# A change to a kernel

A Trainium2 kernel in raw Bass for eight cores. Each change is traced through the code before it is run; then its result is given, and at the end why.

## The inputs

From the reference program:

~~~python
D_MODEL = 2048
BATCH = 1
SEQ = 16384
DEPTH = 1
HEAD_DIM = 128
HEADS_PER_GROUP = 8
DILATION_GROUPS = ((128, 1), (512, 4), (2048, 16))
N_GROUPS = len(DILATION_GROUPS)
N_QKV_HEADS = N_GROUPS * HEADS_PER_GROUP
ATTN_QKV_WIDTH = N_QKV_HEADS * HEAD_DIM
ATTN_OUT_WIDTH = HEADS_PER_GROUP * HEAD_DIM
ROT_DIM = HEAD_DIM // 4
ROPE_THETA = 500000.0
CONV_WIDTH = D_MODEL
CONV_K = 3
EPS = 1e-6
SPLIT_SIZES = (ATTN_QKV_WIDTH, ATTN_QKV_WIDTH, ATTN_QKV_WIDTH, ATTN_OUT_WIDTH,
               CONV_WIDTH, CONV_WIDTH, CONV_WIDTH, CONV_WIDTH,
               D_MODEL, D_MODEL)
PROJ_WIDTH = sum(SPLIT_SIZES)
SPLIT_POINTS = tuple(int(s) for s in np.cumsum(SPLIT_SIZES)[:-1])
NEG_INF = -1e30
kernel_name = "hybrid_dilated_attn_shortconv_gated_merge"
def setup_inputs(seed: int = 0) -> dict:
    key = jax.random.key(seed)
    ks = jax.random.split(key, 13)
    f32 = jnp.float32
    x = jax.random.normal(ks[0], (BATCH, SEQ, D_MODEL), f32)
    c = jax.random.normal(ks[1], (BATCH, D_MODEL), f32)
    offset = jax.random.randint(ks[2], (BATCH, 1), 0, 1024, dtype=jnp.int32)
    positions = (jnp.arange(SEQ, dtype=jnp.int32)[None, :] + offset).astype(jnp.int32)
    g_pre = 1.0 + 0.05 * jax.random.normal(ks[3], (DEPTH, D_MODEL), f32)
    w_ada = 0.5 * D_MODEL ** -0.5 * jax.random.normal(ks[4], (DEPTH, D_MODEL, 3 * D_MODEL), f32)
    b_ada = 0.02 * jax.random.normal(ks[5], (DEPTH, 3 * D_MODEL), f32)
    w_in = D_MODEL ** -0.5 * jax.random.normal(ks[6], (DEPTH, D_MODEL, PROJ_WIDTH), f32)
    conv_w = CONV_K ** -0.5 * jax.random.normal(ks[7], (DEPTH, CONV_K, CONV_WIDTH), f32)
    w_attn_o = ATTN_OUT_WIDTH ** -0.5 * jax.random.normal(ks[8], (DEPTH, ATTN_OUT_WIDTH, D_MODEL), f32)
    w_conv_o = CONV_WIDTH ** -0.5 * jax.random.normal(ks[9], (DEPTH, CONV_WIDTH, D_MODEL), f32)
    w_o = D_MODEL ** -0.5 * jax.random.normal(ks[10], (DEPTH, D_MODEL, D_MODEL), f32)
    g_post = 1.0 + 0.05 * jax.random.normal(ks[11], (DEPTH, D_MODEL), f32)
    return {"x": x, "c": c, "positions": positions, "g_pre": g_pre, "w_ada": w_ada,
            "b_ada": b_ada, "w_in": w_in, "conv_w": conv_w, "w_attn_o": w_attn_o,
            "w_conv_o": w_conv_o, "w_o": w_o, "g_post": g_post}
~~~

## The kernel

This version passes the check below. Parts that the changes do not touch are left out, as marked.

~~~python
from contextlib import ExitStack
import numpy as np
import concourse.bass as bass
import concourse.mybir as mybir
from concourse.bass_utils import run_bass_kernel_spmd
F32 = mybir.dt.float32
BF16 = mybir.dt.bfloat16
I32 = mybir.dt.int32
U8 = mybir.dt.uint8
AF = mybir.ActivationFunctionType
ALU = mybir.AluOpType
AX = mybir.AxisListType.X
ESZ = {F32: 4, BF16: 2, I32: 4, U8: 1}
NCORES = 8
D = 2048
SEQ = 16384
TOK = SEQ // NCORES
HALO = 2048
KC = D // 128
EPS = 1e-6
CELL = 256
KB = 1024
SBUF_BYTES = 207 * KB
CF_GPRE = 0
CF_BADA = 16
CF_C = 48
CF_CONVW = 64
CF_INVF = 112
CF_ONE = 113
CF_HV = 114
CF_EPS = 115
NCF = 116
GEN = (0, 1, 2, 3)
HIB = (4, 5, 6, 7)
ALLB = (0, 1, 2, 3, 4, 5, 6, 7)
SBK = (4, 5)
PTB = 6
OBK = 7
GROUPS = (1, 0, 2)
HG = (128, 512, 2048)
B_Q, B_K, B_V, B_Z, B_CV, B_GA, B_GC, B_CO, B_WO = 0, 24, 48, 72, 80, 144, 160, 176, 192
NBLK = 208
ALLQ = 96
SCALE = float(128 ** -0.5)
def weight_units():
    us = []
    for base in (B_K, B_V):
        us += [[base + 16 + 4 * a + j for j in range(4)] for a in range(2)]
    for g in GROUPS:
        for base in (B_V, B_K, B_Q):
            us += [[base + 8 * g + 4 * a + j for j in range(4)] for a in range(2)]
    for hf in range(2):
        for c in range(16):
            us.append([B_CV + 4 * c + j for j in range(4)])
            if c in (13, 14):
                us.append([B_Z + 4 * (c - 13) + j for j in range(4)])
        for f in range(16):
            us.append([("ao", f), B_GA + f, B_CO + f, B_GC + f])
    for n in range(4):
        us.append([B_WO + 4 * n + j for j in range(4)])
    return us
UNITS = weight_units()
NU = len(UNITS)
def unit_slot(u):
    if u < 4:
        return (0, 4, 8, 16)[u]
    if u >= NU - 2:
        return 8 + 4 * (u - (NU - 2))
    return 4 * (u % 2)
# ... lines 70 to 84 left out
    def put(self, k, **kw):
        self.items.append(dict(k=k, **kw))
    def use(self, pool):
        if isinstance(pool, int):
            b = pool
        else:
            i = self.rr.get(pool, 0)
            self.rr[pool] = (i + 1) % len(pool)
            b = pool[i]
        self.n_use += 1
        prev, self.bank_use[b] = self.bank_use[b], self.n_use
        return b, self.n_use, prev
    def ring(self, name, size):
        n = self.ring_n.get(name, 0)
        self.ring_n[name] = n + 1
        return n % size, n, (n - size if n >= size else None)
    def at(self, n, fn):
        self.events.setdefault(n, []).append(fn)
    def sub_tick(self):
        for fn in self.events.pop(self.tick_n, ()):
            fn()
        self.tick_n += 1
    def next_unit(self, first):
        u = self.u
        self.u += 1
        assert UNITS[u][0] == first, (u, UNITS[u], first)
        return u
    def weights(self, u, j):
        self.put("w", u=u, j=j)
    def used(self, u, j, last):
        self.block_used[u, j] = last
        if u in (2, 3):
            return
        nxt = u + 4 if u < 2 else u + 2
        if nxt < NU - 2:
            self.weights(nxt, j)
    def att_tick(self):
        for x in self.later:
            x[0] -= 1
        while self.later and self.later[0][0] <= 0:
            self.later.pop(0)[1]()
        i, m = divmod(self.apos, 3)
        if m == 0:
            if i < len(self.quads):
                ui, b = self.quads[i]
                self.put("scores", i=i, ui=ui, b=b, ps=[self.use(SBK[0]), self.use(SBK[1])])
            elif i < ALLQ:
                return
        elif m == 1:
            if 0 <= i - 2 < ALLQ:
                ui, b = self.quads[i - 2]
                self.put("av", i=i - 2, ui=ui, b=b, ps=self.use(OBK))
            if i < ALLQ:
                ui, b = self.quads[i]
                if ui % 8 < 7 and b == 1:
                    self.put("att_load", ui=ui + 1)
        elif 0 <= i - 1 < ALLQ:
            self.put("turn", i=i - 1, ps=self.use(PTB))
            if i < ALLQ:
                ui, b = self.quads[i]
                if ui % 8 < 7 and b == 2:
                    self.put("att_perm", ui=ui + 1)
        if i <= ALLQ + 1:
            self.apos += 1
def group_of(ui):
    return GROUPS[ui // 8], ui % 8
def x_buf(k):
    if k >= 16 or k % 4 < 2:
        return k % 2
    return k % 4 if k < 4 else 2 + k % 4
def x_before(k):
    return next((n for n in range(k - 1, -1, -1) if x_buf(n) == x_buf(k)), None)
def cond_part(n):
    if n < 16:
        return (n,), 2048, 2048
    h, m = divmod(n - 16, 8)
    return (2 * m, 2 * m + 1), 1024 * h, 1024
def make_order():
    o = Order()
    o.put("x", n=0)
    o.put("x", n=1)
# ... lines 166 to 195 left out
    ps = o.use(7)
    o.put("tr", T=0, p=7, ps=ps)
    o.put("ev", T=0, p=7, ps=ps)
    def prep(T, p):
        ps = o.use(HIB)
        o.put("tr", T=T, p=p, ps=ps)
        o.put("ev", T=T, p=p, ps=ps)
    def norm(k):
        o.put("norm", n=k)
        for k2 in range(k + 1, 32):
            if x_before(k2) == k:
                o.put("x", n=k2)
# ... lines 208 to 213 left out
        o.at(n0, lambda T=T: o.put("pos_h", T=T))
        o.at(n1, lambda T=T: o.put("tab_h", T=T))
# ... lines 216 to 220 left out
    for T, keys in ((0, True), (1, True), (0, False), (1, False), (2, True), (2, False), (3, True), (3, False)):
# ... lines 222 to 232 left out
        else:
            for ch in range(2):
                for s in range(4):
# ... lines 236 to 240 left out
                    o.sub_tick()
    def gate(i):
        if i == 0:
            o.put("gate_first")
            o.put("gate_load", kc=0)
        elif i < KC:
            o.put("gate_load", kc=i)
            o.put("gate_mul", kc=i - 1)
        elif i == KC:
            o.put("gate_mul", kc=KC - 1)
            o.put("gate_bias")
        elif i < KC + 5:
            o.put("gate_row", n=i - KC - 1, ps=o.use(HIB))
        else:
            o.put("gate_store")
    for i in range(KC + 6):
        o.at(94 + 2 * i, lambda i=i: gate(i))
    def own_tick():
        o.sub_tick()
        o.att_tick()
    def enqueue(gi):
        for h in range(8):
            for b in range(4):
                o.quads.append((8 * gi + h, b))
    for gi, g in enumerate(GROUPS):
        hn = (128, 512, 0)[g]
        for ch in range(2):
# ... lines 268 to 309 left out
    def conv(hf, c):
        u = o.next_unit(B_CV + 4 * c)
        zt, o.side = o.side, []
        def zstep():
            if zt:
                o.put("a_turn", ps=o.use(HIB), **zt.pop(0))
        halves = 3 if hf == 0 else 2
        for j in range(2):
            for x in range(halves):
                ps = o.use(GEN)
                o.put("feat", what="cc" if j == 0 else "cx", hf=hf, c=c, x=x, u=u, j=j, ps=ps, n=342 if hf == 0 else 512)
                if j == 0:
                    zstep()
                if hf == 1 or x != 1:
                    o.att_tick()
# ... lines 325 to 331 left out
                    zstep()
                o.att_tick()
            o.used(u, j, ps[1])
    def zunit(hf, ch):
        u = o.next_unit(B_Z + 4 * ch)
        late = []
        for s in range(2):
            o.put("o_load", hf=hf, ch=ch, s=s)
        for s in range(8):
            if s + 2 < 8:
                o.put("o_load", hf=hf, ch=ch, s=s + 2)
            T, s4 = divmod(8 * hf + s, 4)
            ps = o.use(GEN)
            o.put("tokm", what="z", T=4 + T, s=s4, u=u, ps=ps, hf=hf, ch=ch, zs=s)
            if len(late) >= 3:
                o.put("a_turn", ps=o.use(HIB), **late.pop(0))
            late.append(dict(hf=hf, ch=ch, s=s))
            o.att_tick()
        for j in range(4):
            o.used(u, j, ps[1])
        o.side += late
# ... lines 353 to 370 left out
    for hf in range(2):
# ... lines 372 to 404 left out
    def __init__(self, e, sem, sems, notes):
        self.e, self.sem, self.sems, self.notes = e, sem, sems, notes
        self.n = 0
        self.seen = {}
    def wait_ge(self, sem, value):
        if value > self.seen.get(sem, 0):
            self.seen[sem] = value
            self.e.wait_ge(self.sems[sem], value)
    def tick(self, *names):
        self.n += 1
        for name in names:
            self.notes[name] = (self.sem, self.n)
        return self.sems[self.sem], 1
    def own(self):
        return self.sem, self.n
class Transfers(Queue):
    def __init__(self, e, sems, notes, landed):
        Queue.__init__(self, e, None, sems, notes)
        self.landed = landed
    def land(self, sem, *names):
        self.landed[sem] = self.landed.get(sem, 0) + 16
        for name in names:
            self.notes[name] = (sem, self.landed[sem])
        return self.sems[sem], 16
class FirstPass(dict):
    def __missing__(self, name):
        return None, 0
def build(at):
    nc = bass.Bass("TRN2", target_bir_lowering=False)
    xin = nc.dram_tensor("xin", [HALO + TOK, D], F32, kind="ExternalInput").ap()
    pos_d = nc.dram_tensor("pos32", [128, HALO + TOK], I32, kind="ExternalInput").ap()
    cf_d = nc.dram_tensor("cstf", [128, NCF], F32, kind="ExternalInput").ap()
    id_d = nc.dram_tensor("ident", [128, 128], F32, kind="ExternalInput").ap()
    mk_d = nc.dram_tensor("masks", [128, 1024], F32, kind="ExternalInput").ap()
    bg_d = nc.dram_tensor("bgate", [1, D], F32, kind="ExternalInput").ap()
    gp_d = nc.dram_tensor("gpost", [128, D], F32, kind="ExternalInput").ap()
    wada_d = nc.dram_tensor("wada", [KC, 128, 3 * D], F32, kind="ExternalInput").ap()
    w_d = nc.dram_tensor("wblk", [NBLK, 128, KC * 128], F32, kind="ExternalInput").ap()
    wao_d = nc.dram_tensor("wao", [16, 128, 8 * 128], F32, kind="ExternalInput").ap()
    out_d = nc.dram_tensor("out", [TOK, D], F32, kind="ExternalOutput").ap()
    q_d = [nc.dram_tensor("qs%d" % g, [1024, TOK], BF16).ap() for g in range(3)]
    k_d = [nc.dram_tensor("ks%d" % g, [1024, TOK], BF16).ap() for g in range(3)]
    kh_d = [nc.dram_tensor("kh%d" % g, [1024, HG[g]], BF16).ap() for g in range(3)]
    v_d = [nc.dram_tensor("vs%d" % g, [TOK, 1024], BF16).ap() for g in range(3)]
    vh_d = [nc.dram_tensor("vh%d" % g, [HG[g], 1024], BF16).ap() for g in range(3)]
    o_d = [nc.dram_tensor("os%d" % g, [TOK, 1024], F32).ap() for g in range(3)]
    md_d = [nc.dram_tensor("md%d" % g, [TOK, 16], F32).ap() for g in range(3)]
    gg_d = nc.dram_tensor("ggs", [128, D], F32).ap()
    o = make_order()
    ORDER = o.items
    notes = {}
    landed = {}
    with ExitStack() as st:
        arena = st.enter_context(nc.sbuf_tensor("arena", [128, SBUF_BYTES], U8))
        PS = [st.enter_context(nc.psum_tensor("pb%d" % i, [128, 512], F32))[0:128, :] for i in range(8)]
        PSB = [p.bitcast(BF16) for p in PS]
        sems = {}
        def sem(name):
            sems[name] = st.enter_context(nc.semaphore("s_" + name))
        for name in ("pe_done", "act_done", "dve_done"):
            sem(name)
        for name in ("cf", "ident", "mask", "gpost", "bgate", "gg_out", "gg_in", "kh", "md_out", "md_in"):
            sem(name)
        for name, n in (("xt", 6), ("wada", 6), ("gw", 2), ("pos_h", 2), ("pos_o", 4), ("w", 20), ("kst1", 6), ("kst2", 3), ("kst3", 3), ("vst", 3),
                        ("qk", 2), ("v", 2), ("ost", 2), ("o_in", 3), ("res", 2), ("y", 6)):
            for i in range(n):
                sem("%s%d" % (name, i))
        def sb(lo, shape, dtype, parts=128):
            n = int(np.prod(shape)) * ESZ[dtype]
            assert lo + n <= SBUF_BYTES
            ap = arena[0:parts, lo:lo + n]
            if dtype != U8:
                ap = ap.bitcast(dtype)
            if len(shape) == 2:
                ap = ap.rearrange("p (a b) -> p a b", a=shape[0])
            elif len(shape) == 3:
                ap = ap.rearrange("p (a b c) -> p a b c", a=shape[0], b=shape[1])
            return ap
        class Region:
            def __init__(self, lo, end):
                self.p, self.end = lo, end
            def buf(self, shape, dtype, parts=128):
                lo = (self.p + CELL - 1) // CELL * CELL
                self.p = lo + int(np.prod(shape)) * ESZ[dtype]
                assert self.p <= self.end, "region overflow by %d" % (self.p - self.end)
                return sb(lo, shape, dtype, parts)
        rs = Region(0, 5 * KB)
        cf = rs.buf([NCF], F32)
        identB = rs.buf([128], BF16)
# ... lines 494 to 500 left out
        E0 = HT0 + 16 * KB
# ... lines 502 to 504 left out
        MI0 = GC0 + 32 * KB
        HX = sb(E0, [KC, 1026], BF16)
        O0, O3 = sb(HT0, [KC, 512], BF16), sb(O3B, [KC, 512], BF16)
        H3b = sb(GC0 + 16 * KB, [KC, 512], BF16)
        H = [O0, HX[:, :, 514:1026], O0, H3b, HX[:, :, 2:514], HX[:, :, 514:1026], O0, O3]
# ... lines 510 to 533 left out
        ost = [ra.buf([4, 128], F32) for _ in range(2)]
# ... lines 535 to 550 left out
        aT_lo = CV0 - 16 * KB
# ... lines 552 to 557 left out
        sg = [sb(CV0 + 2 * KB * i, [512], F32) for i in range(4)]
        gcT = sb(GC0, [KC, 1024], BF16)
        mT = [sb(MI0, [KC, 1024], BF16), sb(E0, [KC, 1024], BF16)]
        def mix_bufs(lo, end):
            r = Region(lo, end)
            return dict(o=[[r.buf([512], F32) for _ in range(3)] for _ in range(3)], sz=[r.buf([512], F32) for _ in range(3)],
                        a=[r.buf([512], BF16) for _ in range(4)], md=r.buf([3, 8, 16], F32), w=r.buf([3, 8, 8], F32), m=r.buf([8, 8], F32),
                        e=r.buf([3, 8, 8], F32))
        CB = [mix_bufs(MI0, aT_lo), mix_bufs(E0, E0 + 32 * KB)]
        ry = Region(MI0 + 32 * KB, SBUF_BYTES)
        yb = [sb(x, [D], F32) for x in (HT0, HT0 + 8 * KB, O3B, O3B + 8 * KB)] + [ry.buf([D], F32) for _ in range(2)]
        xo = [ry.buf([D], F32) for _ in range(2)]
        gg = ry.buf([D], F32)
        ssp = ry.buf([16, 4], F32)
        sst = [ry.buf([4], F32) for _ in range(2)]
        junk = ry.buf([512], BF16)
        def perm(g, T, dst):
            if g == 0:
                return dst[:, 512 * T:512 * T + 512], (lambda ap: ap)
            if g == 1:
                return dst[:, 512 * T:512 * T + 512].rearrange("p (r j) -> p r j", r=4), (lambda ap: ap.rearrange("p (j r) -> p r j", r=4))
            return (dst.rearrange("p (r i) -> p r i", r=16)[:, :, 32 * T:32 * T + 32], lambda ap: ap.rearrange("p (i r) -> p r i", r=16))
        def near_perm(g, dst):
            if g == 1:
                return dst.rearrange("p (r j) -> p r j", r=4), (lambda ap: ap.rearrange("p (j r) -> p r j", r=4))
            return dst[:, 0:HG[g]], (lambda ap: ap)
        def prev_of(g, t):
            if g == 0:
                return ("H", 0) if t == 0 else ("O", t - 1)
            if g == 1:
                return ("H", t) if t < 4 else ("O", t - 4)
            return ("H", t)
        def kv_views(ui, g, t):
            B = ua[ui % 2]
            kH = B["kH"] if g == 2 else khs[ui % 2]
            vH = B["vH"] if g == 2 else vhs[ui % 2]
            w, pt = prev_of(g, t)
            kp = (kH if w == "H" else B["kO"])[:, 128 * pt:128 * pt + 128]
            vp = (vH if w == "H" else B["vO"])[:, pt, :]
            return kp, vp, B["kO"][:, 128 * t:128 * t + 128], B["vO"][:, t, :], w == "H"
        def o_before(hf, ch, s):
            if s >= 3:
                return hf, ch, s - 3
            return (hf, 0, (6, 7, 5)[s]) if ch == 1 else None
        def tensor_program(e):
            q = Queue(e, "pe_done", sems, notes)
            def bank(ps):
                if ps[2] is not None:
                    q.wait_ge(*at["free", ps[2]])
                return PS[ps[0]]
            def tile_ready(T):
                q.wait_ge(*at["ev", T, 6])
                q.wait_ge(*at["ev", T, 7])
            for it in ORDER:
                k = it["k"]
                if k == "mod_sum":
# ... lines 614 to 616 left out
                    if h:
                        q.wait_ge(*at["free", "mod %d" % (h - 1)])
                    for i in ((range(16, 32), range(8), range(8, 16))[h]):
                        ins = e.matmul(PS[7][:, i:i + 1], lhsT=acc[:, 128 * i:128 * i + 128], rhs=cf[:, CF_ONE:CF_ONE + 1], start=True, stop=True)
                    ins.then_inc(*q.tick(("mod_sum", h)))
                elif k == "tr":
                    T, p, ps = it["T"], it["p"], it["ps"]
# ... lines 624 to 632 left out
                elif k == "feat":
# ... lines 634 to 666 left out
                    for kc in range(nk):
                        if what == "halo_k" and it["T"] == 0:
                            q.wait_ge(*at["ev", 0, kc // 2])
                        ins = e.matmul(pv, lhsT=wb[:, kc, :], rhs=rhs[:, kc, :], start=(kc == 0), stop=(kc == nk - 1))
                    ins.then_inc(*q.tick(*names))
                elif k == "tokm":
                    what, u, ps = it["what"], it["u"], it["ps"]
# ... lines 674 to 681 left out
                        if what == "halo_v" and s == 3:
                            names.append(("halo_v", it["T"], it["ch"]))
                    pv = bank(ps)
                    for kc in range(KC):
                        q.wait_ge(*at["w", u, kc // 4])
                        ins = e.matmul(pv, lhsT=lhs[:, kc, 128 * s:128 * s + 128], rhs=slotT[unit_slot(u) + kc // 4][:, kc % 4, :],
                                       start=(kc == 0), stop=(kc == KC - 1))
                    ins.then_inc(*q.tick(*names))
                elif k == "scores":
                    i, ui, b = it["i"], it["ui"], it["b"]
                    g, h = group_of(ui)
                    q.wait_ge(*at["qk", ui])
                    if g == 2:
                        q.wait_ge(*at["perm", ui])
                    for t4 in range(4):
# ... lines 697 to 705 left out
                        if t4 % 2 == 1:
                            ins.then_inc(*q.tick(("grp", ps[1]), ("scores", i)))
                elif k == "turn":
                    i, ps = it["i"], it["ps"]
# ... lines 710 to 716 left out
                elif k == "av":
# ... lines 718 to 722 left out
                    for t4 in range(4):
                        _, vp, _, vc, _ = kv_views(ui, g, 4 * b + t4)
                        for x, vv in enumerate((vp, vc)):
                            c0 = (t4 * 2 + x) * 128
                            ins = e.matmul(pv[:, 128 * t4:128 * t4 + 128], lhsT=ptb[i % 2][:, c0:c0 + 128], rhs=vv, start=(x == 0), stop=(x == 1))
                    ins.then_inc(*q.tick(("grp", ps[1]), ("av", i)))
                elif k == "gate_row":
                    n, ps = it["n"], it["ps"]
# ... lines 731 to 734 left out
                elif k == "a_turn":
                    hf, ch, s, ps = it["hf"], it["ch"], it["s"], it["ps"]
                    bank(ps)
                    q.wait_ge(*at["a", hf, ch, s])
                    for x in range(4):
                        ins = e.transpose(out=PSB[ps[0]][:, 128 * x:128 * x + 128], in_=CB[hf]["a"][s % 4][:, 128 * x:128 * x + 128], identity=identB)
                    ins.then_inc(*q.tick(("grp", ps[1]), ("a_turn", hf, ch, s)))
        def scalar_program(e):
            q = Queue(e, "act_done", sems, notes)
            def full(ps):
                q.wait_ge(*at["grp", ps[1]])
                return PS[ps[0]]
            for it in ORDER:
                k = it["k"]
                if k == "norm":
# ... lines 750 to 756 left out
                    elif T == 1:
                        q.wait_ge(*at["norm", kk - 4])
                    e.activation(out=xh_, in_=x_, func=AF.Square, accum_out=s_[:, 0:1]).then_inc(*q.tick())
                    q.wait_ge(*at["cf"])
                    q.wait_ge(*q.own())
                    e.activation(out=s_[:, 2:3], in_=s_[:, 0:1], func=AF.Sqrt, scale=1.0 / D, bias=cf[:, CF_EPS:CF_EPS + 1]).then_inc(*q.tick(("rms", kk)))
                elif k in ("tab_h", "tab_o"):
                    T = it["T"]
# ... lines 765 to 781 left out
                elif k == "feat":
# ... lines 783 to 807 left out
                    elif what == "cc":
# ... lines 809 to 819 left out
                        dst = ccf[:, 342 * x:342 * x + 342] if hf == 0 else ccs[x]
                        e.copy(out=dst, in_=pv[:, 0:n]).then_inc(*q.tick(("free", ps[1]), ("cc", hf, c, x)))
                    elif what == "zc":
                        hf, c, x = it["hf"], it["c"], it["x"]
                        pv = full(ps)
                        q.wait_ge(*at["cx", hf, c, 2 if hf == 0 else 1])
                        e.activation(out=ccs[x], in_=pv, func=AF.Silu).then_inc(*q.tick(("free", ps[1]), ("zc", hf, c, x)))
                    elif what in ("ga", "gc"):
                        hf, f, x = it["hf"], it["f"], it["x"]
# ... lines 829 to 831 left out
                        else:
                            q.wait_ge(*at["merged", hf, f - 1, x])
                        e.activation(out=sg[x if what == "ga" else 2 + x], in_=pv, func=AF.Sigmoid).then_inc(*q.tick(("free", ps[1]), (what + "_sig", hf, f, x)))
                elif k == "tokm":
                    what, ps = it["what"], it["ps"]
                    pv = full(ps)
                    if what in ("halo_v", "near_v", "own_v"):
                        if it["st"][2] is not None:
                            q.wait_ge(*at["stored", "vst", it["st"][2]])
                        e.copy(out=vst[it["st"][0]], in_=pv).then_inc(*q.tick(("free", ps[1]), ("staged", "vst", it["st"][1])))
                    elif what == "z":
                        hf, ch, s = it["hf"], it["ch"], it["zs"]
                        if o_before(hf, ch, s):
                            q.wait_ge(*at[("a",) + o_before(hf, ch, s)])
                        e.activation(out=CB[hf]["sz"][s % 3], in_=pv, func=AF.Silu).then_inc(*q.tick(("free", ps[1]), ("z_silu", hf, ch, s)))
                    else:
                        t, n = it["t"], it["n"]
                        if t >= 6:
                            q.wait_ge(*at["out", t - 6])
                        elif n == 0:
                            q.wait_ge(*at["md", 2])
                        e.copy(out=yb[t % 6][:, 512 * n:512 * n + 512], in_=pv).then_inc(*q.tick())
                        if t or n:
                            q.wait_ge(*squared)
                        e.activation(out=junk, in_=pv, func=AF.Square, accum_out=ssp[:, t, n:n + 1]).then_inc(*q.tick(("free", ps[1]), ("sq", t, n)))
                        squared = q.own()
                elif k == "scores":
                    i, ui, b = it["i"], it["ui"], it["b"]
# ... lines 860 to 863 left out
                    else:
                        q.wait_ge(*at["gg"])
                    for t4 in range(4):
                        e.activation(out=prb[(i % 2) * 4 + t4], in_=smb[t4 // 2][:, (t4 % 2) * 256:(t4 % 2) * 256 + 256], func=AF.Exp, scale=SCALE,
                                     bias=negm[i % 2][:, t4:t4 + 1], accum_out=md_sb[g][:, 4 * b + t4, h, 1:2]).then_inc(*q.tick(("exp", i, t4)))
                elif k == "av":
                    i, ps = it["i"], it["ps"]
                    pv = full(ps)
                    if i >= 2:
                        q.wait_ge(*at["ost", i - 2])
                    e.copy(out=ost[i % 2], in_=pv.rearrange("p (t d) -> p t d", t=4)).then_inc(*q.tick(("free", ps[1]), ("o", i)))
                elif k == "att_perm" and group_of(it["ui"])[0] == 2:
                    ui = it["ui"]
# ... lines 877 to 897 left out
        def vector_program(e):
            q = Queue(e, "dve_done", sems, notes)
            def full(ps):
                q.wait_ge(*at["grp", ps[1]])
                return PS[ps[0]]
            def tt(out, a, b, op, *names):
                e.tensor_tensor(out=out, in0=a, in1=b, op=op).then_inc(*q.tick(*names))
# ... lines 905 to 922 left out
            for it in ORDER:
# ... lines 924 to 956 left out
                elif k in ("tab_h", "tab_o"):
                    T = it["T"]
# ... lines 959 to 961 left out
                    MAGIC = 12582912.0
                    C1 = 6.28125
                    C2 = float(np.float32(2.0 * np.pi - 6.28125))
                    PI_LO = 3.1415925
# ... lines 966 to 999 left out
                elif k == "feat":
                    what, ps = it["what"], it["ps"]
                    if what == "halo_k" and it["pair"]:
                        T = it["T"]
# ... lines 1004 to 1077 left out
                    elif what == "gc":
# ... lines 1079 to 1084 left out
                        if f == 0:
                            q.wait_ge(*at["a_turn", hf, 1, 7])
                        tt(mT[hf][:, f, 512 * x:512 * x + 512], sg[x], sg[2 + x], ALU.add, ("merged", hf, f, x))
                elif k == "taps":
                    hf, c = it["hf"], it["c"]
                    cw = CF_CONVW + 3 * c
                    q.wait_ge(*q.own())
                    e.tensor_scalar(out=ubuf, in0=pbuf[:, 2:1026], scalar1=cf[:, cw + 2:cw + 3], scalar2=None, op0=ALU.mult).then_inc(*q.tick())
                    for x in (1, 0):
                        q.wait_ge(*q.own())
                        e.scalar_tensor_tensor(out=ubuf, in0=pbuf[:, x:x + 1024], scalar=cf[:, cw + x:cw + x + 1], in1=ubuf,
                                               op0=ALU.mult, op1=ALU.add).then_inc(*q.tick(("taps", hf, c)))
                    pbuf_read = q.own()
                elif k == "tokm" and it["what"] == "z":
                    hf, ch, s = it["hf"], it["ch"], it["zs"]
                    C = CB[hf]
                    ob = C["o"][s % 3]
                    q.wait_ge(*at["o_in", hf, ch, s])
                    q.wait_ge(*at["mixed", hf])
                    for g in range(3):
# ... lines 1105 to 1109 left out
                        tt(ob[0], ob[0], ob[g], ALU.add)
                    q.wait_ge(*q.own())
                    q.wait_ge(*at["z_silu", hf, ch, s])
                    if ch or s >= 4:
                        q.wait_ge(*at["a_turn", hf, ch if s >= 4 else 0, (s - 4) % 8])
                    tt(C["a"][s % 4], ob[0], C["sz"][s % 3], ALU.mult, ("a", hf, ch, s))
                elif k == "mix":
                    hf = it["hf"]
                    C = CB[hf]
# ... lines 1119 to 1121 left out
                    M = C["m"]
# ... lines 1123 to 1162 left out
                elif k == "turn":
                    i, ps = it["i"], it["ps"]
                    full(ps)
                    if i >= 2:
                        q.wait_ge(*at["av", i - 2])
                    e.tensor_copy(out=ptb[i % 2], in_=PSB[ps[0]]).then_inc(*q.tick(("free", ps[1]), ("turned", i)))
                elif k == "gate_mul":
                    kc = it["kc"]
                    q.wait_ge(*at["gw", kc])
                    if kc == 0:
                        q.wait_ge(*at["tr", 6, 7])
                        e.tensor_scalar(out=gacc, in0=gw[0], scalar1=cf[:, CF_C:CF_C + 1], scalar2=None, op0=ALU.mult).then_inc(*q.tick(("gate_mul", kc)))
                    else:
                        q.wait_ge(*q.own())
                        e.scalar_tensor_tensor(out=gacc, in0=gw[kc % 2], scalar=cf[:, CF_C + kc:CF_C + kc + 1], in1=gacc, op0=ALU.mult, op1=ALU.add).then_inc(*q.tick(("gate_mul", kc)))
                elif k == "gate_bias":
                    q.wait_ge(*q.own())
# ... lines 1180 to 1186 left out
                elif k == "fin":
                    t = it["t"]
                    sb_, y = sst[t % 2], yb[t % 6]
                    q.wait_ge(*at["sq", t, 3])
                    e.reduce_sum(out=sb_[:, 0:1], in_=ssp[:, t, :], axis=AX).then_inc(*q.tick(("sum_sq", t)))
                    q.wait_ge(*at["out_rms", t])
                    e.reciprocal(out=sb_[:, 2:3], in_=sb_[:, 1:2]).then_inc(*q.tick())
                    q.wait_ge(*at["gg_in"])
                    q.wait_ge(*q.own())
                    e.scalar_tensor_tensor(out=y, in0=y, scalar=sb_[:, 2:3], in1=gg, op0=ALU.mult, op1=ALU.mult).then_inc(*q.tick())
                    q.wait_ge(*at["res", t])
                    q.wait_ge(*q.own())
                    tt(y, y, xo[t % 2], ALU.add, ("fin", t))
        def gpsimd_program(e):
            q = Transfers(e, sems, notes, landed)
            e.dma_start(out=identB, in_=id_d).then_inc(*q.land("ident", ("ident")))
            e.dma_start(out=msk, in_=mk_d).then_inc(*q.land("mask", ("mask")))
            for it in ORDER:
                k = it["k"]
                if k == "pos_h":
                    T = it["T"]
                    if T >= 2:
                        q.wait_ge(*at["rope_h", T - 2])
                    e.dma_start(out=tabH[T % 2][1], in_=pos_d[:, 512 * T:512 * T + 512]).then_inc(*q.land("pos_h%d" % (T % 2), ("pos", "tab_h", T)))
                elif k == "pos_o":
                    T = it["T"]
                    q.wait_ge(*at["halo_v", 3, 0])
                    e.dma_start(out=sinO[:, 512 * T:512 * T + 512], in_=pos_d[:, HALO + 512 * T:HALO + 512 * T + 512]).then_inc(*q.land("pos_o%d" % T, ("pos", "tab_o", T)))
                elif k == "w":
                    u, j = it["u"], it["j"]
                    s = unit_slot(u) + j
                    if u < 4:
                        q.wait_ge(*at["wada", 30])
                        if u == 3:
                            q.wait_ge(*at["cond", 28 if j == 0 else 29])
                    elif u < 6:
                        q.wait_ge(*at["grp", o.block_used[u - 4, j]])
                    elif u < NU - 2:
                        q.wait_ge(*at["grp", o.block_used[u - 2, j]])
                    else:
                        q.wait_ge(*at["yc", 1, 15, 1])
                    b = UNITS[u][j]
                    if isinstance(b, tuple):
                        e.dma_start(out=slotF[s][:, 0:8, :], in_=wao_d[b[1]].rearrange("p (a b) -> p a b", a=8)).then_inc(*q.land("w%d" % s, ("w", u, j)))
                    else:
                        e.dma_start(out=slotF[s], in_=w_d[b].rearrange("p (a b) -> p a b", a=KC)).then_inc(*q.land("w%d" % s, ("w", u, j)))
        def sync_program(e):
            q = Transfers(e, sems, notes, landed)
            e.dma_start(out=cf, in_=cf_d).then_inc(*q.land("cf", ("cf")))
            for it in ORDER:
# ... lines 1237 to 1356 left out
                elif k == "gate_store":
                    q.wait_ge(*at["gate", 3])
                    e.dma_start(out=gg_d, in_=gpb).then_inc(*q.land("gg_out", ("gg")))
                elif k == "mix":
                    hf = it["hf"]
                    if hf == 0:
                        q.wait_ge(*at["av", 95])
                        q.wait_ge(*at["ost", 94])
                        q.wait_ge(*at["ost", 95])
                    else:
                        q.wait_ge(*at["gc", 0, 15, 1])
                    q.wait_ge(*at["md", 2])
                    for g in range(3):
                        e.dma_start(out=CB[hf]["md"][:, g, :, :], in_=md_d[g].rearrange("(n p) c -> p n c", p=128)[:, 8 * hf:8 * hf + 8, :]).then_inc(
                            *q.land("md_in", ("md_in", hf)))
                elif k == "o_load":
                    hf, ch, s = it["hf"], it["ch"], it["s"]
                    n = 8 * hf + s
                    if o_before(hf, ch, s):
                        q.wait_ge(*at[("a",) + o_before(hf, ch, s)])
                    for g in range(3):
                        e.dma_start(out=CB[hf]["o"][s % 3][g], in_=o_d[g][128 * n:128 * n + 128, 512 * ch:512 * ch + 512]).then_inc(
                            *q.land("o_in%d" % (s % 3), ("o_in", hf, ch, s)))
                elif k == "gg_load":
                    q.wait_ge(*at["merged", 1, 15, 1])
                    e.dma_start(out=gg, in_=gg_d).then_inc(*q.land("gg_in", ("gg_in")))
                elif k == "res":
                    t = it["t"]
                    r = HALO + 128 * t
                    if t >= 2:
                        q.wait_ge(*at["fin", t - 2])
                    e.dma_start(out=xo[t % 2], in_=xin[r:r + 128, :]).then_inc(*q.land("res%d" % (t % 2), ("res", t)))
                elif k == "fin":
                    t = it["t"]
                    q.wait_ge(*at["fin", t])
                    e.dma_start(out=out_d[128 * t:128 * t + 128, :], in_=yb[t % 6]).then_inc(*q.land("y%d" % (t % 6), ("out", t)))
            for t in range(10, 16):
                q.wait_ge(*at["out", t])
        with nc.Block() as block:
# ... lines 1396 to 1401 left out
def build_program():
    return build(build(FirstPass())[1])[0]
def _fblocks(w, kc):
    K, N = w.shape
    nb = N // 128
    a = w.reshape(kc, 128, nb, 128)
    return np.ascontiguousarray(a.transpose(2, 1, 0, 3)).reshape(nb, 128, kc * 128)
def _tblocks(w):
    K, N = w.shape
    a = w.reshape(4, 4, 128, N // 512, 512)
    return np.ascontiguousarray(a.transpose(3, 0, 2, 1, 4)).reshape(N // 512 * 4, 128, 2048)
_PROG = {}
def kernel(x, c, positions, g_pre, w_ada, b_ada, w_in, conv_w, w_attn_o, w_conv_o, w_o, g_post):
# ... lines 1415 to 1444 left out
    def colT(v, n):
        return np.asarray(v, f32).reshape(n, 128).T
# ... lines 1447 to 1450 left out
    NEG = f32(-1e30)
# ... lines 1452 to 1455 left out
    for core in range(NCORES):
# ... lines 1457 to 1471 left out
        cstf[:, CF_INVF] = np.tile(inv_freq, 8)
# ... lines 1473 to 1484 left out
    res = run_bass_kernel_spmd(_PROG["nc"], in_maps, core_ids=list(range(NCORES)))
# ... lines 1486 to 1488 left out
~~~

## The check

Each version is built for the chip and then run in the instruction-level simulator with its race detector on. The run must end, and the outputs must be finite and agree with the reference within bounds. A version can fail by a data race, a semaphore race, a deadlock, NaN or inf, wrong values, a read of memory that it has not written, or a refusal by the build. The simulator fills memory that was never written with NaN and refuses most reads of bytes that still belong to an earlier tile.

## Change 1, to the kernel above

~~~diff
--- before.py
+++ after.py
@@ -61,6 +61,8 @@
     return us
 UNITS = weight_units()
 NU = len(UNITS)
+O_RING = (5, 3)
+A_RING = (6, 4)
 def unit_slot(u):
     if u < 4:
         return (0, 4, 8, 16)[u]
@@ -159,6 +161,9 @@
         return (n,), 2048, 2048
     h, m = divmod(n - 16, 8)
     return (2 * m, 2 * m + 1), 1024 * h, 1024
+def fin_parts(t):
+    n = 4 if t == TOK // 128 - 1 else 1
+    return [(D // n * i, D // n * i + D // n) for i in range(n)]
 def make_order():
     o = Order()
     o.put("x", n=0)
@@ -254,7 +259,7 @@
         else:
             o.put("gate_store")
     for i in range(KC + 6):
-        o.at(94 + 2 * i, lambda i=i: gate(i))
+        o.at(94 + 2 * i + (4 if i > KC else 0), lambda i=i: gate(i))
     def own_tick():
         o.sub_tick()
         o.att_tick()
@@ -318,7 +323,7 @@
             for x in range(halves):
                 ps = o.use(GEN)
                 o.put("feat", what="cc" if j == 0 else "cx", hf=hf, c=c, x=x, u=u, j=j, ps=ps, n=342 if hf == 0 else 512)
-                if j == 0:
+                if j == 1:
                     zstep()
                 if hf == 1 or x != 1:
                     o.att_tick()
@@ -332,18 +337,20 @@
                     zstep()
                 o.att_tick()
             o.used(u, j, ps[1])
+        assert not zt
     def zunit(hf, ch):
         u = o.next_unit(B_Z + 4 * ch)
         late = []
-        for s in range(2):
+        ahead = O_RING[hf] - 1
+        for s in range(ahead):
             o.put("o_load", hf=hf, ch=ch, s=s)
         for s in range(8):
-            if s + 2 < 8:
-                o.put("o_load", hf=hf, ch=ch, s=s + 2)
+            if s + ahead < 8:
+                o.put("o_load", hf=hf, ch=ch, s=s + ahead)
             T, s4 = divmod(8 * hf + s, 4)
             ps = o.use(GEN)
             o.put("tokm", what="z", T=4 + T, s=s4, u=u, ps=ps, hf=hf, ch=ch, zs=s)
-            if len(late) >= 3:
+            if len(late) >= A_RING[hf] - 1 - (hf == 0):
                 o.put("a_turn", ps=o.use(HIB), **late.pop(0))
             late.append(dict(hf=hf, ch=ch, s=s))
             o.att_tick()
@@ -466,7 +473,7 @@
         for name in ("cf", "ident", "mask", "gpost", "bgate", "gg_out", "gg_in", "kh", "md_out", "md_in"):
             sem(name)
         for name, n in (("xt", 6), ("wada", 6), ("gw", 2), ("pos_h", 2), ("pos_o", 4), ("w", 20), ("kst1", 6), ("kst2", 3), ("kst3", 3), ("vst", 3),
-                        ("qk", 2), ("v", 2), ("ost", 2), ("o_in", 3), ("res", 2), ("y", 6)):
+                        ("qk", 2), ("v", 2), ("ost", 2), ("o_in", 5), ("res", 2), ("y", 6)):
             for i in range(n):
                 sem("%s%d" % (name, i))
         def sb(lo, shape, dtype, parts=128):
@@ -558,12 +565,12 @@
         sg = [sb(CV0 + 2 * KB * i, [512], F32) for i in range(4)]
         gcT = sb(GC0, [KC, 1024], BF16)
         mT = [sb(MI0, [KC, 1024], BF16), sb(E0, [KC, 1024], BF16)]
-        def mix_bufs(lo, end):
+        def mix_bufs(hf, lo, end):
             r = Region(lo, end)
-            return dict(o=[[r.buf([512], F32) for _ in range(3)] for _ in range(3)], sz=[r.buf([512], F32) for _ in range(3)],
-                        a=[r.buf([512], BF16) for _ in range(4)], md=r.buf([3, 8, 16], F32), w=r.buf([3, 8, 8], F32), m=r.buf([8, 8], F32),
+            return dict(o=[[r.buf([512], F32) for _ in range(3)] for _ in range(O_RING[hf])], sz=[r.buf([512], F32) for _ in range(3)],
+                        a=[r.buf([512], BF16) for _ in range(A_RING[hf])], md=r.buf([3, 8, 16], F32), w=r.buf([3, 8, 8], F32), m=r.buf([8, 8], F32),
                         e=r.buf([3, 8, 8], F32))
-        CB = [mix_bufs(MI0, aT_lo), mix_bufs(E0, E0 + 32 * KB)]
+        CB = [mix_bufs(0, MI0, aT_lo), mix_bufs(1, E0, E0 + 32 * KB)]
         ry = Region(MI0 + 32 * KB, SBUF_BYTES)
         yb = [sb(x, [D], F32) for x in (HT0, HT0 + 8 * KB, O3B, O3B + 8 * KB)] + [ry.buf([D], F32) for _ in range(2)]
         xo = [ry.buf([D], F32) for _ in range(2)]
@@ -595,15 +602,17 @@
             kp = (kH if w == "H" else B["kO"])[:, 128 * pt:128 * pt + 128]
             vp = (vH if w == "H" else B["vO"])[:, pt, :]
             return kp, vp, B["kO"][:, 128 * t:128 * t + 128], B["vO"][:, t, :], w == "H"
-        def o_before(hf, ch, s):
-            if s >= 3:
-                return hf, ch, s - 3
-            return (hf, 0, (6, 7, 5)[s]) if ch == 1 else None
+        def a_step(hf, ch, s, ring):
+            n = 8 * ch + s - ring
+            return (hf, n // 8, n % 8) if n >= 0 else None
         def tensor_program(e):
             q = Queue(e, "pe_done", sems, notes)
+            outs = set()
             def bank(ps):
                 if ps[2] is not None:
                     q.wait_ge(*at["free", ps[2]])
+                    if ps[2] in outs:
+                        q.wait_ge(*at["scaled", ps[2]])
                 return PS[ps[0]]
             def tile_ready(T):
                 q.wait_ge(*at["ev", T, 6])
@@ -682,6 +691,8 @@
                         if what == "halo_v" and s == 3:
                             names.append(("halo_v", it["T"], it["ch"]))
                     pv = bank(ps)
+                    if what == "out":
+                        outs.add(ps[1])
                     for kc in range(KC):
                         q.wait_ge(*at["w", u, kc // 4])
                         ins = e.matmul(pv, lhsT=lhs[:, kc, 128 * s:128 * s + 128], rhs=slotT[unit_slot(u) + kc // 4][:, kc % 4, :],
@@ -737,7 +748,7 @@
                     bank(ps)
                     q.wait_ge(*at["a", hf, ch, s])
                     for x in range(4):
-                        ins = e.transpose(out=PSB[ps[0]][:, 128 * x:128 * x + 128], in_=CB[hf]["a"][s % 4][:, 128 * x:128 * x + 128], identity=identB)
+                        ins = e.transpose(out=PSB[ps[0]][:, 128 * x:128 * x + 128], in_=CB[hf]["a"][(8 * ch + s) % A_RING[hf]][:, 128 * x:128 * x + 128], identity=identB)
                     ins.then_inc(*q.tick(("grp", ps[1]), ("a_turn", hf, ch, s)))
         def scalar_program(e):
             q = Queue(e, "act_done", sems, notes)
@@ -841,16 +852,13 @@
                         e.copy(out=vst[it["st"][0]], in_=pv).then_inc(*q.tick(("free", ps[1]), ("staged", "vst", it["st"][1])))
                     elif what == "z":
                         hf, ch, s = it["hf"], it["ch"], it["zs"]
-                        if o_before(hf, ch, s):
-                            q.wait_ge(*at[("a",) + o_before(hf, ch, s)])
-                        e.activation(out=CB[hf]["sz"][s % 3], in_=pv, func=AF.Silu).then_inc(*q.tick(("free", ps[1]), ("z_silu", hf, ch, s)))
+                        if a_step(hf, ch, s, 3):
+                            q.wait_ge(*at[("a",) + a_step(hf, ch, s, 3)])
+                        e.activation(out=CB[hf]["sz"][(8 * ch + s) % 3], in_=pv, func=AF.Silu).then_inc(*q.tick(("free", ps[1]), ("z_silu", hf, ch, s)))
                     else:
                         t, n = it["t"], it["n"]
-                        if t >= 6:
-                            q.wait_ge(*at["out", t - 6])
-                        elif n == 0:
+                        if t == 0 and n == 0:
                             q.wait_ge(*at["md", 2])
-                        e.copy(out=yb[t % 6][:, 512 * n:512 * n + 512], in_=pv).then_inc(*q.tick())
                         if t or n:
                             q.wait_ge(*squared)
                         e.activation(out=junk, in_=pv, func=AF.Square, accum_out=ssp[:, t, n:n + 1]).then_inc(*q.tick(("free", ps[1]), ("sq", t, n)))
@@ -1095,10 +1103,20 @@
                         e.scalar_tensor_tensor(out=ubuf, in0=pbuf[:, x:x + 1024], scalar=cf[:, cw + x:cw + x + 1], in1=ubuf,
                                                op0=ALU.mult, op1=ALU.add).then_inc(*q.tick(("taps", hf, c)))
                     pbuf_read = q.own()
+                elif k == "tokm" and it["what"] == "out":
+                    t, n, ps = it["t"], it["n"], it["ps"]
+                    pv = full(ps)
+                    q.wait_ge(*at["gg_in"])
+                    if t >= 6:
+                        q.wait_ge(*at["out", t - 6])
+                    elif n == 0:
+                        q.wait_ge(*at["md", 2])
+                    tt(yb[t % 6][:, 512 * n:512 * n + 512], pv, gg[:, 512 * n:512 * n + 512], ALU.mult, ("scaled", ps[1]))
                 elif k == "tokm" and it["what"] == "z":
                     hf, ch, s = it["hf"], it["ch"], it["zs"]
                     C = CB[hf]
-                    ob = C["o"][s % 3]
+                    n = 8 * ch + s
+                    ob = C["o"][n % O_RING[hf]]
                     q.wait_ge(*at["o_in", hf, ch, s])
                     q.wait_ge(*at["mixed", hf])
                     for g in range(3):
@@ -1110,9 +1128,9 @@
                         tt(ob[0], ob[0], ob[g], ALU.add)
                     q.wait_ge(*q.own())
                     q.wait_ge(*at["z_silu", hf, ch, s])
-                    if ch or s >= 4:
-                        q.wait_ge(*at["a_turn", hf, ch if s >= 4 else 0, (s - 4) % 8])
-                    tt(C["a"][s % 4], ob[0], C["sz"][s % 3], ALU.mult, ("a", hf, ch, s))
+                    if a_step(hf, ch, s, A_RING[hf]):
+                        q.wait_ge(*at[("a_turn",) + a_step(hf, ch, s, A_RING[hf])])
+                    tt(C["a"][n % A_RING[hf]], ob[0], C["sz"][n % 3], ALU.mult, ("a", hf, ch, s))
                 elif k == "mix":
                     hf = it["hf"]
                     C = CB[hf]
@@ -1191,12 +1209,11 @@
                     e.reduce_sum(out=sb_[:, 0:1], in_=ssp[:, t, :], axis=AX).then_inc(*q.tick(("sum_sq", t)))
                     q.wait_ge(*at["out_rms", t])
                     e.reciprocal(out=sb_[:, 2:3], in_=sb_[:, 1:2]).then_inc(*q.tick())
-                    q.wait_ge(*at["gg_in"])
-                    q.wait_ge(*q.own())
-                    e.scalar_tensor_tensor(out=y, in0=y, scalar=sb_[:, 2:3], in1=gg, op0=ALU.mult, op1=ALU.mult).then_inc(*q.tick())
                     q.wait_ge(*at["res", t])
                     q.wait_ge(*q.own())
-                    tt(y, y, xo[t % 2], ALU.add, ("fin", t))
+                    for x, (c0, c1) in enumerate(fin_parts(t)):
+                        e.scalar_tensor_tensor(out=y[:, c0:c1], in0=y[:, c0:c1], scalar=sb_[:, 2:3], in1=xo[t % 2][:, c0:c1],
+                                               op0=ALU.mult, op1=ALU.add).then_inc(*q.tick(("fin", t, x), ("fin", t)))
         def gpsimd_program(e):
             q = Transfers(e, sems, notes, landed)
             e.dma_start(out=identB, in_=id_d).then_inc(*q.land("ident", ("ident")))
@@ -1371,12 +1388,12 @@
                             *q.land("md_in", ("md_in", hf)))
                 elif k == "o_load":
                     hf, ch, s = it["hf"], it["ch"], it["s"]
-                    n = 8 * hf + s
-                    if o_before(hf, ch, s):
-                        q.wait_ge(*at[("a",) + o_before(hf, ch, s)])
+                    n, i = 8 * hf + s, (8 * ch + s) % O_RING[hf]
+                    if a_step(hf, ch, s, O_RING[hf]):
+                        q.wait_ge(*at[("a",) + a_step(hf, ch, s, O_RING[hf])])
                     for g in range(3):
-                        e.dma_start(out=CB[hf]["o"][s % 3][g], in_=o_d[g][128 * n:128 * n + 128, 512 * ch:512 * ch + 512]).then_inc(
-                            *q.land("o_in%d" % (s % 3), ("o_in", hf, ch, s)))
+                        e.dma_start(out=CB[hf]["o"][i][g], in_=o_d[g][128 * n:128 * n + 128, 512 * ch:512 * ch + 512]).then_inc(
+                            *q.land("o_in%d" % i, ("o_in", hf, ch, s)))
                 elif k == "gg_load":
                     q.wait_ge(*at["merged", 1, 15, 1])
                     e.dma_start(out=gg, in_=gg_d).then_inc(*q.land("gg_in", ("gg_in")))
@@ -1388,8 +1405,9 @@
                     e.dma_start(out=xo[t % 2], in_=xin[r:r + 128, :]).then_inc(*q.land("res%d" % (t % 2), ("res", t)))
                 elif k == "fin":
                     t = it["t"]
-                    q.wait_ge(*at["fin", t])
-                    e.dma_start(out=out_d[128 * t:128 * t + 128, :], in_=yb[t % 6]).then_inc(*q.land("y%d" % (t % 6), ("out", t)))
+                    for x, (c0, c1) in enumerate(fin_parts(t)):
+                        q.wait_ge(*at["fin", t, x])
+                        e.dma_start(out=out_d[128 * t:128 * t + 128, c0:c1], in_=yb[t % 6][:, c0:c1]).then_inc(*q.land("y%d" % (t % 6), ("out", t)))
             for t in range(10, 16):
                 q.wait_ge(*at["out", t])
         with nc.Block() as block:
~~~

### Trace

**Step 1. The hunks.**
- `O_RING = (5, 3)`, `A_RING = (6, 4)`: ring depths for the o and a buffers, per half.
- `fin_parts`: token tile 15 goes out in four column parts of 512.
- `gate` events with i > KC move four ticks later.
- `conv`: the first `zstep()` moves from j == 0 to j == 1, and `assert not zt` is added.
- `zunit`: 4 loads ahead for hf 0 and 2 for hf 1. Turns begin at 4 pending for hf 0 and 3 for hf 1.
- Semaphores `o_in` grow from 3 to 5.
- `mix_bufs` takes its depths from hf. `a_step` replaces `o_before`.
- `bank` also waits on `("scaled", id)` for banks listed in `outs`.
- ScalarE loses the copy into `yb`. VectorE gains `yb = pv * gg`, reading PSUM.
- `fin` becomes one fused multiply-add per part, and the output DMA follows the parts.

**Step 2. Ring indices in `zunit`, hf 0.** With n = 8*ch + s, the load of n uses slot n % 5 and waits on `a` of n-5. First trip: n = 0..3 load without a wait, and at s = 0 n = 4 is loaded. At s = 1, n = 5 goes to slot 0 and waits on `a` 0, whose z item came earlier. At ch 1, n = 8..11 wait on `a` 3..6, then n = 12 waits on `a` 7. Last trip: n = 15, slot 0, waits on `a` 10. Vector's `a` multiply comes after all reads of the slot, so each reuse is ordered. For hf 1, ring 3: load s+2 waits on `a` s-1, and ch 1 begins with n = 8 waiting on n = 5. Every wait names an earlier item.

**Step 3. Semaphore `o_in`.** Each load adds 3 × 16, and the wait takes the recorded total after the third. Can two loads on one semaphore be in flight? The second waits on `a` of the first, and Vector waited on `("o_in", ...)` before that. Between halves, hf 1's n = 0 uses `o_in0` after hf 0's n = 15; sync has by then waited on `at["gc", 0, 15, 1]` in `mix`, late in the first half. No mixed count arises.

**Step 4. Ring `a` and a possible deadlock.** hf 0: `a` n needs turn n-6. At s = 4 turn 0 is issued, so n = 6 finds it; n = 8 needs turn 2 (s = 6), n = 9 needs turn 3 (s = 7), and n = 10 needs turn 4, in the conv between the z units. n = 14 needs turn 8, issued at ch 1 s = 4. hf 1: n = 4 needs turn 0, at s = 3; n = 8 needs turn 4, at s = 7; n = 9 needs turn 5, in the side steps. ScalarE's `sz` waits on `a` n-3. No cycle appears. Transposes read `(8*ch+s) % A_RING[hf]`, the index Vector writes.

**Step 5. `assert not zt`.** Four items remain after an hf 0 unit and three after hf 1. The j == 1 loop gives 3 or 2 steps, and a second `zstep()` remains in partly omitted `conv` lines. One later call suffices for each half. That loop's trip count is not fully printed, but its body calls `zstep` at least once.

**Step 6. Space.** `CB[0]`: o 30 KiB, sz 6, a 6, small parts 3,328 bytes, so 46,336 bytes against 32,000 before. `aT_lo - MI0` cannot be formed, because CV0 is omitted. `CB[1]` keeps its size. The larger `CB[0]` reaches over `yb[4]` and `yb[5]`, used only at the end. Its neighbours during attention are omitted; sync's loads wait on `av` 95 and the `ost` stores.

**Step 7. Gate events.** The last becomes 94 + 42 + 4 = 140. `sub_tick` runs in the halo loops and in every `own_tick`. The total is not fully printed; the move is only four ticks, and rows still follow the bias in order.

**Step 8. `fin`.** `scaled` writes of `yb` are Vector's own, and `q.wait_ge(*q.own())` after the reciprocal covers them. `sb_[:, 2:3]` is finished too. Parts of tile 15 are 0:512 through 1536:2048, disjoint. The DMA waits on `("fin", t, x)`; `("fin", t)` ends as the last part; `("out", 15)` takes the full total on `y3`. The previous user, tile 9, was awaited by Vector through `out` t-6. The value is (y·gg)·r + x, as before. `gg_in` is loaded before fin 0 in sync's queue, since the old code also needed it there.

**Step 9. `yb` writes by Vector.** `full(ps)` follows the matmul, so earlier TensorE readers of the aliased bytes are done. The `out` t-6 and `md` 2 waits moved along. One tensor input is in PSUM (`pv`) and one in SBUF (`gg`); the output is SBUF fp32. The operands are legal.

**Step 10. The PSUM bank of an out tile.** Question: what orders its two readers? ScalarE:

`pv = full(ps)`, then `q.wait_ge(*squared)`, then `e.activation(out=junk, in_=pv, func=AF.Square, ...)` posting `free`.

Vector:

`pv = full(ps)`, waits on `gg_in` and `out` t-6, then `tt(yb[...], pv, gg[...], ALU.mult, ("scaled", ps[1]))`.

Both start from the same `grp`. Vector waits on nothing from the Square of this bank, and ScalarE waits on nothing called `scaled`. The write side is closed: `bank` waits for `free` and `scaled` before TensorE reuses the bank.

Take t = 0, n = 0: ScalarE starts after `grp` and `md`, Vector after `grp`, `gg_in` and `md`. At t = 3, n = 2 with `gg` resident, both can become ready at the same increment of `pe_done`. Both read all 512 fp32 columns of 128 partitions in the same bank, in all four quadrants.

The Trainium skill's PSUM page says two engines on one bank and quadrant at once raise `PSUM_COLLISION`, ScalarE reads with VectorE reads included, and that the hardware does not arbitrate. Before the change both reads were on ScalarE, in queue order. The removed `e.copy` took that order away.

**Step 11. Can something else separate them?** `squared` orders ScalarE with itself only. `("sq", t, 3)` is awaited by Vector in `fin`, after that tile's four `tt`s. Neither lies between the two reads of one bank. Over 64 out items nothing keeps them apart.

**Step 12. Weighing.** The rings, semaphores, split output and fused multiply-add close on printed lines. The space for `CB[0]` and the omitted conv loop stay open without evidence of failure. The finding is an unordered ScalarE and VectorE access to one PSUM bank, on each out tile. Two reads cannot disturb a value in an ordinary race model, so a pass remains possible if only writes count. The forecast is a bank conflict reported as a data race.

Verdict before the run: it fails with a data race (chance of passing: 42 in 100).

### Result

The version failed with a data race.

~~~text
PsumBankConflict: PSUM bank conflict (core 0): DVE READ(pb0) and the earlier Activation READ(pb0) both use PSUM bank 0, partitions 0-31, and nothing orders them: the earlier instruction is Activation instruction #1289 and engine DVE is only synchronized with Activation instructions through #1288.
Prior Instruction I-23403 : ACT Activation out=[dt.bfloat16@arena_set+105216:[[105984, 128], [1, 512]], dt.float32@arena_set+52416:[[52992, 128], [1, 1]]] in=[dt.float32@pb0_set:[[512, 128], [1, 512]], 0, 1, 0] func=ActivationFunctionType.Square  update:S[s_act_done]++1
Current Instruction I-27542 : DVE TensorTensor out=[dt.float32@arena_set+1152:[[52992, 128], [1, 512]]] in=[dt.float32@pb0_set:[[512, 128], [1, 512]], dt.float32@arena_set+50368:[[52992, 128], [1, 512]]] op=AluOpType.mult  update:S[s_dve_done]++1
~~~

## Trying a fix

Step 10 of the trace found this fault. The message's Activation #1289 is the `AF.Square` of `pb0` and its DVE TensorTensor is the multiply by `gg`. DVE is synchronized only through #1288, one short of that Square. The repair must order these reads; waiting on `("sq", t, n)` does so per bank.

~~~diff
--- before.py
+++ after.py
@@ -1112,4 +1112,5 @@
                     elif n == 0:
                         q.wait_ge(*at["md", 2])
+                    q.wait_ge(*at["sq", t, n])
                     tt(yb[t % 6][:, 512 * n:512 * n + 512], pv, gg[:, 512 * n:512 * n + 512], ALU.mult, ("scaled", ps[1]))
                 elif k == "tokm" and it["what"] == "z":
~~~

Each multiply now starts after the Square of its own bank, and `bank` still waits for `free` and `scaled` before a rewrite. The Square never waits for that multiply, and both engines follow `ORDER`, so no cycle appears. No semaphore or space is added. The remaining risk is a second fault behind the first, in the split `fin` or the later out tiles; their printed waits appear complete, so a pass is likely. Chance of passing: 89 in 100.

The patched version passed the check.

The pass confirms that ordering each bank's Square before its multiply removes the reported race, and that the ring, gate and split `fin` hunks hold together in the simulator; no hunk was tested alone, and the patched version was not run on a chip. The patch cures the fault. It gives up the overlap of the two reads of one bank. A wait on `scaled` before the Square would be another place to mend.

## Why change 1 failed

The deciding rule is in the Trainium skill's PSUM page: two engines on one bank and quadrant conflict, even read against read. A chip would be harmed when the reads overlap: the page reports `PSUM_COLLISION` and mostly wrong data for colliding reads. The failing version on a chip: not run.

In the kernel before change 1, `e.copy` and the Square were both on ScalarE, one queue.

The trace in hindsight. The verdict before the run was right. Step 10 decided it: it found the two unordered readers, took t = 0, n = 0 as its first case, and cited the read-against-read rule; step 11 ruled out `squared` and `("sq", t, 3)`. Step 8's "as before" holds only up to rounding, since the old code formed (y·r)·gg + x.

The first result settles step 12's doubt whether two reads count: they do for the checker. That message comes from the run, so the build's `assert not zt` and the overflow assert in `Region.buf` held for `CB[0]`'s 46,336 bytes; that closes step 5's doubt and the fit of `CB[0]` in step 6. Those two, step 7's tick total and the place of `fin` after the four multiplies in step 11 rested on left-out lines; the patched version's pass shows no fault in them.

To carry over. When a change puts two accesses of one PSUM bank and quadrant on different engines, as here a read moved from ScalarE to VectorE, look for waits, direct or through other instructions, that put one access after the other; a shared wait on the matmul and a guard on the bank's reuse do not order them, and two reads at once still conflict.
